# A change to a kernel

A Trainium2 kernel in raw Bass. Each change is traced through the code before it is run; then its result is given, and at the end why.

## The inputs

From the reference program:

~~~python
D_MODEL = 1024
BATCH = 1
SEQ = 128
DEPTH = 2
DEC_BATCH = 1
DEC_SEQ = 256
PAST_LEN = 128
GRID_W = 64
N_MIXERS = 2
EPS = 1e-6
N_MOD = 9
D_FF = 2816
FFN_RES = 0.5
D_RNN = 1280
RG_BLOCKS = 10
RG_BLOCK = D_RNN // RG_BLOCKS
CONV_W = 4
CONV_PAD_L = (CONV_W - 1) // 2
RG_C = 8.0
GLA_HEADS = 4
GLA_QK = D_MODEL // 2
GLA_V = D_MODEL
GLA_DK = GLA_QK // GLA_HEADS
GLA_DV = GLA_V // GLA_HEADS
GLA_RANK = 16
GLA_TAU = 16.0
GLA_CHUNK = 32
GLA_IN = 2 * GLA_QK + 2 * GLA_V + 2 * GLA_RANK
kernel_name = "hybrid_rglru_gla_diffusion_step"
~~~

The reference program's inputs, by name, type and shape:

~~~text
x_prompt: float32 [1, 128, 1024]
x_sample: float32 [1, 256, 1024]
c: float32 [1, 1024]
state_rglru: float32 [1, 1, 2, 1280]
state_gla: float32 [1, 1, 2, 4, 128, 256]
c_ctx: float32 [1024]
ada_w: float32 [2, 1024, 9216]
ada_b: float32 [2, 9216]
norm_g: float32 [2, 3, 1024]
ffn_w_in: float32 [2, 2, 1024, 5632]
ffn_w_out: float32 [2, 2, 2816, 1024]
rg_w_in: float32 [1, 1024, 2560]
rg_conv_w: float32 [1, 4, 1280]
rg_conv_b: float32 [1, 1280]
rg_w_a: float32 [1, 2, 10, 128, 128]
rg_b_a: float32 [1, 2, 1280]
rg_w_i: float32 [1, 2, 10, 128, 128]
rg_b_i: float32 [1, 2, 1280]
rg_lambda: float32 [1, 2, 1280]
rg_w_out: float32 [1, 1280, 1024]
gla_w_in: float32 [1, 1024, 3104]
gla_w_g2: float32 [1, 2, 16, 512]
gla_b_g: float32 [1, 2, 512]
gla_norm: float32 [1, 1024]
gla_w_out: float32 [1, 1024, 1024]
final_norm: float32 [1024]
~~~

## The kernel

This version passes the check below. Parts that the changes do not touch are left out, as marked.

~~~python
from contextlib import ExitStack
import numpy as np
import concourse.bass as bass
from concourse import mybir
F32 = mybir.dt.float32
F32R = mybir.dt.float32r
U8 = mybir.dt.uint8
ACT = mybir.ActivationFunctionType
ALU = mybir.AluOpType
P = 128
D = 1024
DC = D // P
TP, TS = 128, 256
T = TP + TS
# ... lines 15 to 19 left out
DF = 2816
FC = DF // P
DR = 1280
RC = DR // P
CW = 4
HEADS = 4
DV = 256
RANK = 16
TAU = 16.0
QSCALE = float(P) ** -0.5
NT = T // P
# ... lines 31 to 33 left out
XW = TP + 2 + TS
XGROUPS = [(0, TP, 0), (TP + 2, TS, 1)]
HALF = RC // 2
RING = 4
KH = FC // 2
WMAX = KH * P
# ... lines 40 to 45 left out
BASE, WIDTH, COUNT = {}, [], {}
for _name, _n, _w in PHASES:
    assert _n % RING == 0
    BASE[_name], COUNT[_name] = len(WIDTH), _n
    WIDTH += [_w] * _n
# ... lines 51 to 63 stand in the diff
                  ("conv_w", RC * CW), ("conv_b", RC), ("gate_b", 4 * RC), ("lam", 2 * RC), ("h0", 2 * RC),
                  ("gla_b", 2 * HEADS), ("gla_g", DC), ("wz", DC * 2 * RANK), ("ident", P)]:
    SMALL[_name] = (_at, _at + _w)
    _at += _w
SMALL_W = _at
def build(nc, d):
    ctx = ExitStack()
    def sb(name, shape, dt=F32, scope=None):
        return (scope or ctx).enter_context(nc.sbuf_tensor(name, shape, dt))
    def sem(name):
        return ctx.enter_context(nc.semaphore(name))
    with ctx:
        x = sb("x", [P, DC, T])
        raw = sb("raw", [P, RING, WMAX])
        w_hi_sb = sb("w_hi_sb", [P, RING, WMAX], F32R)
        w_lo_sb = sb("w_lo_sb", [P, RING, WMAX], F32R)
        ada_raw = sb("ada_raw", [P, ADA_RING, DC * P])
        small = sb("small", [P, SMALL_W])
# ... lines 82 to 88 stand in the diff
        eps = sb("eps", [P, 1])
        rgc = sb("rgc", [P, 12, 2 * RC])
        rg_state = sb("rg_state", [P, 2, RC])
        tmp_a = sb("tmp_a", [P, 2, XW])
        tmp_b = sb("tmp_b", [P, 2, XW])
        ss = sb("ss", [P, T])
        sq = sb("sq", [P, T])
# ... lines 96 to 99 left out
        h_hi = sb("h_hi", [P, DC, T], F32R, hbuf_scope)
        h_lo = sb("h_lo", [P, DC, T], F32R, hbuf_scope)
        ffn_scope = ExitStack()
        a_hi = sb("a_hi", [P, FC, T], F32R, ffn_scope)
        a_lo = sb("a_lo", [P, FC, T], F32R, ffn_scope)
# ... lines 105 to 115 left out
        qk = sb("qk", [P, HEADS, 2, T], F32, gla_scope)
        vt = sb("vt", [P, NT, HEADS * DV], F32, gla_scope)
        sr = sb("sr", [P, DC, T], F32, gla_scope)
        bcum = sb("bcum", [P, HEADS, 2, T], F32, gla_scope)
# ... lines 120 to 124 left out
        wg2 = sb("wg2", [2 * RANK, 2, HEADS * P], F32, gla_scope)
# ... lines 126 to 128 left out
        ga = sb("ga", [P, HALF, XW], F32, rgb_scope)
        gv = sb("gv", [P, HALF, XW], F32, rgb_scope)
# ... lines 131 to 137 left out
        extra = sb("extra", [P, 2 * D], F32, ctx)
# ... lines 139 to 142 left out
        mst = extra[:, 2 * DV:4 * DV].rearrange("p (a b) -> p a b", a=2)
        at = 4 * DV
# ... lines 145 to 157 stand in the diff
        bank += [ctx.enter_context(nc.psum_tensor(f"bank{i}", [P, 512], F32)) for i in (6, 7)]
# ... lines 159 to 161 left out
        def sm(name):
            a, b = SMALL[name]
            return small[:, a:b]
# ... lines 165 to 169 left out
        conv_b = sm("conv_b")
        lam = sm("lam")
# ... lines 172 to 178 stand in the diff
        s0 = ada_raw[:, :, :].rearrange("p a b -> p (a b)").rearrange("p (h d v) -> p h d v", h=HEADS, d=2)
# ... lines 180 to 189 left out
        w_used = sem("w_used")
        drained = sem("drained")
        ada_loaded = [sem(f"ada_loaded{s}") for s in range(ADA_RING)]
        ada_first_loaded = [sem(f"ada_first_loaded{s}") for s in range(RING)]
        ada_used = sem("ada_used")
        csil_ready = sem("csil_ready")
        ada_half = sem("ada_half")
        ada_by_dve = sem("ada_by_dve")
        turn_taken = sem("turn_taken")
        crow_loaded = sem("crow_loaded")
        crow_ready = sem("crow_ready")
        consts = sem("consts")
# ... lines 202 to 204 left out
        dve_seq = sem("dve_seq")
        act_seq = sem("act_seq")
# ... lines 207 to 213 left out
        hhi_ready = sem("hhi_ready")
        h_ready = sem("h_ready")
        silu_ready = sem("silu_ready")
        ahi_ready = sem("ahi_ready")
        a_ready = sem("a_ready")
# ... lines 219 to 231 left out
        rg_yc = sem("rg_yc")
        rg_yhi = sem("rg_yhi")
        rg_yready = sem("rg_yready")
        rgc_ready = sem("rgc_ready")
        gelu_ready = sem("gelu_ready")
        z_done = sem("z_done")
        z_copied = sem("z_copied")
        zz_done = sem("zz_done")
        sp_ready = sem("sp_ready")
        zz_drained = sem("zz_drained")
        b_ready = sem("b_ready")
# ... lines 243 to 251 left out
        rg_a = sem("rg_a")
        rg_a2 = sem("rg_a2")
# ... lines 254 to 271 left out
        oghi = sem("oghi")
        og_ready = sem("og_ready")
        class Seq:
            def __init__(self, eng, s):
                self.eng, self.s, self.n, self.i, self.per = eng, s, 0, None, 0
            def value(self):
                return self.n if self.i is None else self.i * self.per + self.n
            def mark(self, ins):
                ins.then_inc(self.s, 1)
                self.n += 1
            def wait(self):
                self.eng.wait_ge(self.s, self.value())
            def step(self, ins):
                self.mark(ins)
                self.wait()
# ... lines 287 to 293 left out
        def row_major(ap, q, n):
# ... lines 295 to 300 stand in the diff
        osum_ps = bank[1][:, T:T + HEADS * NT]
        diags = [diag[:, :, :], sq_last[:, :].rearrange("p (a b) -> p a b", a=NT)]
        block = ctx.enter_context(nc.Block())
        @block.sync
        def _(sp):
            def load_block(src, i, b):
                s = b % RING
                sp.dma_start(raw[:, s, 0:src.shape[2]],
                             src[bass.ds(RING * i + b, 1)].rearrange("a p k -> p (a k)")).then_inc(w_loaded[s], 16)
            def phase(name, src):
                base = BASE[name]
                start = 0 if base else 1
                with sp.Fori(start, COUNT[name] // RING) as i:
                    for b in range(RING):
                        sp.wait_ge(w_split, RING * i + (base + b - RING + 1))
                        load_block(src, i, b)
            sp.dma_start(small[:, :], d["small"]).then_inc(small_loaded, 16)
            sp.dma_start(extra[:, :], d["c_row"].to_broadcast([P, 2 * D])).then_inc(crow_loaded, 16)
            per = ADA_START // RING
# ... lines 320 to 339 stand in the diff
                phase(name, d[name])
                if name == "gla_qk":
                    sp.wait_ge(ada_used, 2 * ADA_PER_LAYER)
                    sp.dma_start(ada_raw[:, :, :].rearrange("p a b -> p (a b)"), d["s0"]).then_inc(s0_loaded, 16)
# ... lines 344 to 348 left out
            sp.wait_ge(out_done, 16 * DC)
            sp.wait_ge(state_out, 16 * (HEADS + 1))
        @block.gpsimd
        def _(pool):
            seq = Seq(pool, pool_seq)
            pool.memset(ones[:, :], 1.0).then_inc(consts, 1)
            pool.memset(eps[:, :], EPS).then_inc(consts, 1)
# ... lines 356 to 374 stand in the diff
            def sum_squares(q, ada=None, per=0):
# ... lines 376 to 379 left out
                for m in range(DC - 1):
# ... lines 381 to 390 left out
                    add = nc.gpsimd.tensor_tensor(ss[:, :], ss[:, :], sq[:, :], ALU.add)
                    if m == DC - 2:
                        add.then_inc(ss_ready, 1)
# ... lines 394 to 419 stand in the diff
                    pool.wait_ge(osum_done, hd)
                nc.gpsimd.tensor_tensor(ss[:, :], qk[:, hd, 0, :], qk[:, hd, 0, :], ALU.mult)
                nc.gpsimd.tensor_tensor(sq[:, :], qk[:, hd, 1, :], qk[:, hd, 1, :], ALU.mult).then_inc(osum, 1)
            for hd in range(HEADS):
                pool.wait_ge(b_ready, 2 * hd + 2)
# ... lines 425 to 447 left out
        def _(pe):
            def tile(out, slot, ks, hi, lo, start, stop, at=0):
                for j, k in enumerate(ks):
                    w = slice((at + j) * P, (at + j + 1) * P)
                    pe.matmul(out, w_hi_sb[:, slot, w], hi[k], start=start and j == 0, stop=False)
                    pe.matmul(out, w_hi_sb[:, slot, w], lo[k], start=False, stop=False)
                    last = pe.matmul(out, w_lo_sb[:, slot, w], hi[k], start=False,
                                     stop=stop and j == len(ks) - 1)
                return last
# ... lines 457 to 463 stand in the diff
                pe.wait_ge(sq_ready, q + 1)
                for t in range(NT):
                    tok = slice(t * P, (t + 1) * P)
# ... lines 467 to 491 stand in the diff
                        pe.wait_ge(w_split, RING * i + (base + b + 1))
                        tile(bank[b][:, 0:T], b, ks, *chunks, True, True).then_inc(w_used, 1)
            def ffn_out(f):
                base, n = BASE[f"ffn_out{f}"], COUNT[f"ffn_out{f}"]
                with pe.Fori(0, n // RING) as i:
                    for b in range(RING):
                        half, t = b % 2, b // 2
# ... lines 499 to 515 stand in the diff
                        last = pe.matmul(ada_ps[:, j, :], ada_first[:, n, k * P:(k + 1) * P], csil[:, k, :],
                                         start=k == 0, stop=k == DC - 1)
# ... lines 518 to 524 stand in the diff
            for b in range(4):
                pe.wait_ge(w_split, base + b + 1)
                for t in range(RC):
                    g = b * RC + t
                    m = (b // 2) * HALF + t // 2
                    if g >= RING:
# ... lines 531 to 550 stand in the diff
                pe.wait_ge(w_split, base + b + 1)
# ... lines 552 to 568 stand in the diff
                pe.wait_ge(w_split, base + b + 1)
                if b == 0:
                    pe.wait_ge(drained, base)
# ... lines 572 to 577 stand in the diff
                        pe.matmul(out, h_hi[:, b, tok], w_hi_sb[:, s, c], start=b == 0, stop=False)
                        pe.matmul(out, h_hi[:, b, tok], w_lo_sb[:, s, c], start=False, stop=False)
                        last = pe.matmul(out, h_lo[:, b, tok], w_hi_sb[:, s, c], start=False, stop=b == DC - 1)
                last.then_inc(w_used, 1)
# ... lines 582 to 668 left out
            for hd in range(HEADS):
                pe.wait_ge(odiag, hd + 1)
                if hd == 0:
                    pe.wait_ge(r_copied, DC)
# ... lines 673 to 679 stand in the diff
        def _(act):
            A = nc.scalar.activation
            seq = Seq(act, act_seq)
            def hi_of(n, i=None, per=0):
                s = n % RING
                off = 0 if i is None else i
                act.wait_ge(w_loaded[s], off * 16 + 16 * (n // RING + 1))
# ... lines 687 to 690 left out
            def ahead(n):
                if n + RING < BLOCKS:
                    hi_of(n + RING)
            def norm_stats(q):
                if q == 0:
                    act.wait_ge(x_loaded, 16)
                    act.wait_ge(consts, 2)
                else:
                    act.wait_ge(x_ready, DC * q)
                A(sq_last[:, :], x[:, DC - 1, :], ACT.Square).then_inc(sq_ready, 1)
                nc.scalar.preload_act_table_set("sqrt_and_others")
                act.wait_ge(sum_done, q + 1)
                A(rstd[:, 0:NT], sum_ps, ACT.Sqrt, bias=eps[:, :], scale=1.0 / D).then_inc(std_ready, 1)
            def norm_apply(q, tables):
                nc.scalar.preload_act_table_set(tables)
                layer, j = layer_of(q)
                for m in range(DC):
                    act.wait_ge(y_ready, DC * q + m + 1)
                    for t0, n, g in GROUPS:
                        shift = mod[:, layer, 3 * j * DC + m, g:g + 1]
                        last = A(col_major(h_hi[:, m, t0:t0 + n], q, n), row_major(tmp_a[:, m % 2, t0:t0 + n], q, n),
                                 ACT.Identity, bias=shift)
                    last.then_inc(hhi_ready, 1)
            def norm(q, tables):
                norm_stats(q)
                norm_apply(q, tables)
# ... lines 717 to 737 left out
            def only_weights(name):
                for b in range(COUNT[name]):
                    ahead(BASE[name] + b)
# ... lines 741 to 753 left out
            A(csil[:, :, :], csm, ACT.Silu).then_inc(csil_ready, 1)
            act.wait_ge(crow_loaded, 16)
            A(crow, crow, ACT.Silu).then_inc(crow_ready, 1)
# ... lines 757 to 763 stand in the diff
            act.wait_ge(masks_made, 1)
            norm_apply(0, "silu_and_others")
            ffn_in(0)
            A(rgc[:, 5, :], lam, ACT.Abs).then_inc(act_seq, 1)
            seq.n += 1
            seq.wait()
# ... lines 770 to 795 left out
            for b in range(4):
                half, dr = b // 2, b % 2
                for n in range(HALF):
# ... lines 799 to 803 left out
                    for kind, out in ((0, tmp_a[:, c % 2, :]), (1, gix[:, n, :])):
# ... lines 805 to 814 left out
                        A(out, bank[g % RING][:, 0:XW], ACT.Tanh, bias=rgc[:, kind, col],
                          scale=0.5).then_inc(gate_drained, 1)
                    act.wait_ge(gate_drained, b * RC + 2 * n + 1)
                    A(ga[:, n, :], tmp_a[:, c % 2, :], ACT.Exp, bias=rgc[:, 2, col],
                      scale=rgc[:, 2, col]).then_inc(rg_a, 1)
                    A(tmp_b[:, c % 2, :], tmp_a[:, c % 2, :], ACT.Tanh, bias=rgc[:, 4, col],
                      scale=rgc[:, 4, col]).then_inc(rg_act, 1)
# ... lines 822 to 825 left out
                act.wait_ge(rg_dve, (b + 1) * HALF)
                A(gv[:, :, :], gv[:, :, :], ACT.Sqrt, scale=0.25).then_inc(rg_sqrt, 1)
                if b < 3:
                    ahead(base + b)
# ... lines 830 to 841 stand in the diff
            ffn_in(2)
            only_weights("ffn_out2")
            act.wait_ge(x_ready, 4 * DC)
            act.dma_start(wg2[:, :, :], d["wg2"]).then_inc(wg2_loaded, 16)
            norm(4, "natural_log_exp_and_others")
# ... lines 847 to 866 stand in the diff
                    if l:
# ... lines 868 to 870 left out
                        A(e, e, ACT.Exp, scale=1.0 / TAU).then_inc(e_ready, 1)
# ... lines 872 to 921 left out
        def _(dve):
            V = nc.vector
            seq = Seq(dve, dve_seq)
            def lo_of(n, i=None):
                s = n % RING
                off = 0 if i is None else i
                w = WIDTH[n]
                dve.wait_ge(w_hi, off * RING + (n + 1))
                V.tensor_tensor(w_lo_sb[:, s, 0:w], raw[:, s, 0:w], w_hi_sb[:, s, 0:w].bitcast(F32),
                                ALU.subtract).then_inc(w_split, 1)
            def ahead(n):
                if n + RING < BLOCKS:
                    lo_of(n + RING)
            def take_mods(j0, j1, n, src=None):
                dve.wait_ge(ada_used, n)
                bias = ada_b[:, j0:j1].rearrange("p (j a) -> p j a", a=1).to_broadcast([P, j1 - j0, 2])
                out = mod_all[:, j0:j1, :]
                seq.step(V.tensor_tensor(out, out if src is None else src, bias, ALU.add))
# ... lines 940 to 947 left out
            def ada_at(first, b, i=None, per=0):
                n = first + b
                s = n % ADA_RING
                off = 0 if i is None else per * i
                dve.wait_ge(ada_loaded[s], (0 if i is None else i * (16 * per // ADA_RING))
                            + 16 * ((n - ADA_START) // ADA_RING + 1))
                ada_block(ada_raw[:, s, :], mod_all[:, n, :] if i is None else mod_turn[:, b, :],
                          off + (n - ADA_PE), ada_used, off + n)
            def make_gain(q):
                layer, j = layer_of(q)
                g = norm_g[:, q, :].rearrange("p (k a) -> p k a", a=1).to_broadcast([P, DC, 2])
                seq.step(V.scalar_tensor_tensor(gain[:, q, :, :], mod[:, layer, (3 * j + 1) * DC:(3 * j + 2) * DC, :],
                                                1.0, g, ALU.add, ALU.mult))
            def make_halfgate(f):
                layer, j = f // 2, 2 * (f % 2)
                seq.step(V.tensor_scalar(halfgate[:, f, :, :], mod[:, layer, (3 * j + 2) * DC:(3 * j + 3) * DC, :],
                                         0.5, None, ALU.mult))
            def norm_stats(q):
                dve.wait_ge(std_ready, q + 1)
                seq.step(V.reciprocal(rstd[:, 0:NT], rstd[:, 0:NT]))
# ... lines 968 to 975 stand in the diff
                if q == 6:
                    for m in range(DC):
                        V.scalar_tensor_tensor(y_out[:, m, :], x[:, m, :], final_g[:, m:m + 1], rinv,
                                               ALU.mult, ALU.mult).then_inc(h_ready, 1)
                    return
                layer, j = layer_of(q)
# ... lines 982 to 996 left out
                for m in range(DC):
                    if m + 1 < DC:
                        if m:
                            dve.wait_ge(h_ready, DC * q + m)
                        scaled(m + 1)
# ... lines 1002 to 1019 stand in the diff
                        pp = FC - 2 + p if i is None else p
# ... lines 1021 to 1025 left out
                        weights(0)
# ... lines 1027 to 1049 stand in the diff
                    turn(i)
                turn(None)
            def update_x(m, q, bk, scale_of):
                for t0, n, g in GROUPS:
                    last = V.scalar_tensor_tensor(row_major(x[:, m, t0:t0 + n], q, n),
                                                  col_major(bank[bk][:, t0:t0 + n], q, n), scale_of(m, g),
# ... lines 1056 to 1064 stand in the diff
                        update_x(m, None, m % 2, lambda m, g: halfgate[:, f, m, g:g + 1])
                        n_x[0] += 1
# ... lines 1067 to 1077 stand in the diff
                    dve.wait_ge(x_ready, n_x[0])
                    V.sem_inc(drained, 1)
                    ahead(base + b)
            def rg_constants():
# ... lines 1082 to 1088 stand in the diff
                seq.step(V.reciprocal(rgc[:, 10, :], rgc[:, 7, :]))
# ... lines 1090 to 1096 left out
                V.tensor_scalar(rgc[:, 0:2, :], sm("gate_b").rearrange("p (a b) -> p a b", a=2), 0.5, None,
                                ALU.mult).then_inc(rgc_ready, 1)
            n_x = [0]
            dve.wait_ge(small_loaded, 16)
            for n, j in enumerate(ADA_ORDER):
                if j >= ADA_PE:
                    if n < ADA_START // RING:
# ... lines 1104 to 1135 stand in the diff
                if b % 2 == 0:
# ... lines 1137 to 1140 left out
                    for k in range(1, CW):
                        ins = V.scalar_tensor_tensor(xc[:, m, :], xr[:, k:k + XW], conv_w[:, m, k:k + 1],
# ... lines 1143 to 1160 left out
            for b in range(4):
# ... lines 1162 to 1213 left out
                if dr == 0:
                    mm = slice(half * HALF, (half + 1) * HALF)
# ... lines 1216 to 1241 stand in the diff
                V.tensor_scalar(qk[:, b // 2, b % 2, :], bank[b % RING][:, 0:T], 1.0 if b % 2 else QSCALE, None,
                                ALU.mult).then_inc(drained, 1)
# ... lines 1244 to 1263 stand in the diff
            last.then_inc(bl_ready, 1)
# ... lines 1265 to 1364 left out
    pe_blocks = m_tiles(i["ada_w"][0][:, 0:ADA_PE * P])
    dve_blocks = np.swapaxes(i["ada_w"], 1, 2).reshape(2 * ADA_PER_LAYER, P, D)
    first = [pe_blocks[j] if j < ADA_PE else dve_blocks[j] for j in ADA_ORDER]
# ... lines 1368 to 1382 left out
    o["rg_out"] = m_tiles(i["rg_w_out"][0])
    w = i["gla_w_in"][0]
    qk = m_tiles(w[:, 0:1024]).reshape(2, HEADS, P, DC * P)
# ... lines 1386 to 1388 left out
    o["gla_out"] = m_tiles(i["gla_w_out"][0])
    o["s0"] = c_(i["state_gla"][0, 0].transpose(2, 1, 0, 3).reshape(P, HEADS * 2 * DV))
    g2 = np.zeros((2 * RANK, 2, HEADS * P), np.float32)
    for dr in range(2):
# ... lines 1393 to 1396 left out
    wz = w[:, 3072:3072 + 2 * RANK].reshape(DC, P, 2 * RANK).transpose(1, 0, 2)
# ... lines 1398 to 1422 left out
~~~

## The check

Each version is built for the chip and then run in the instruction-level simulator with its race detector on. The run must end, and the outputs must be finite and agree with the reference within bounds. A version can fail by a data race, a semaphore race, a deadlock, NaN or inf, wrong values, a read of memory that it has not written, or a refusal by the build. The simulator fills memory that was never written with NaN and refuses most reads of bytes that still belong to an earlier tile. The race detector takes semaphore waits and drains, with what follows from them, as order. Queue order serves between TensorE's matmuls and transposes, except in the row-tile case below; on another engine it does not order a compute instruction's write after an earlier compute instruction's read, whatever the distance. It also counts as data races, when nothing orders them, two engines on one PSUM bank and 32-partition quadrant, reads included; two matmuls from different row tiles of one tiling mode into one bank and quadrant; and two Pool instructions in which different Q7 cores both read or both write the same 16 partitions, the cores being counted from each operand's start partition. A wait on an engine's compute instruction covers its earlier compute instructions. Most reads of SBUF or PSUM bytes last written under another tensor's name are refused, padding included.

## Change 1, to the kernel above

~~~diff
--- before.py
+++ after.py
@@ -51,13 +51,13 @@
 BLOCKS = len(WIDTH)
 ADA_PER_LAYER = N_MOD * DC
 ADA_START = 2 * DC
-ADA_IN = [2 * FC, FC, FC]
-ADA_OUT = [2 * DC, 2 * DC, DC]
-assert ADA_START + sum(ADA_IN) + sum(ADA_OUT) == 2 * ADA_PER_LAYER
+ADA_IN = FC + 2
+ADA_OUT = 2 * DC
+ADA_MIX = DC
+assert ADA_START + 3 * (ADA_IN + ADA_OUT) + ADA_MIX == 2 * ADA_PER_LAYER
 ADA_PE = 6
 ADA_ORDER = [0, 1, 6, 7, 2, 8, 9, 10, 3, 4, 11, 12, 5, 13, 14, 15]
 ADA_RING = 2
-A_READY0 = 2
 SMALL = {}
 _at = 0
 for _name, _w in [("c", 2 * DC), ("ada_b", 2 * ADA_PER_LAYER), ("norm_g", 6 * DC), ("final_g", DC),
@@ -82,7 +82,7 @@
         csil = sb("csil", [P, DC, 2])
         mod_all = sb("mod_all", [P, 2 * ADA_PER_LAYER, 2])
         mod = mod_all[:, :, :].rearrange("p (l j) c -> p l j c", l=2)
-        mod_turn = sb("mod_turn", [P, RING, 2])
+        mod_turn = sb("mod_turn", [P, 2, 2])
         gain = sb("gain", [P, 6, DC, 2])
         halfgate = sb("halfgate", [P, 4, DC, 2])
         ones = sb("ones", [P, P])
@@ -145,13 +145,12 @@
         bl = extra[:, at:at + 4 * HEADS].rearrange("p (h j) -> p h j", h=HEADS)
         ebl = extra[:, at + 4 * HEADS:at + 6 * HEADS].rearrange("p (h j) -> p h j", h=HEADS)
         at += 6 * HEADS
-        zt = extra[:, at:at + NT * 2 * RANK].rearrange("p (a b) -> p a b", a=NT)
-        at += NT * 2 * RANK
         zT = extra[0:2 * RANK, at:at + T]
         masks = sb("masks", [P, NLEV, P], U8, ctx)
         reset = sb("reset", [P, T], F32, ctx)
-        wz_hi = sb("wz_hi", [P, DC, 2 * RANK], F32R, ctx)
-        wz_lo = sb("wz_lo", [P, DC, 2 * RANK], F32R, ctx)
+        WZ = (DC - 1) * 2 * RANK + P
+        wz_hi = sb("wz_hi", [P, WZ], F32R, ctx)
+        wz_lo = sb("wz_lo", [P, WZ], F32R, ctx)
         bank = [ctx.enter_context(nc.psum_tensor(f"bank{i}", [P, 512], F32)) for i in range(4)]
         wide = ctx.enter_context(nc.psum_tensor("wide", [P, 1024], F32))
         bank += [wide[:, 0:512], wide[:, 512:1024]]
@@ -172,7 +171,7 @@
         h0 = sm("h0").rearrange("p (d m) -> p d m", d=2)
         gla_b = sm("gla_b").rearrange("p (d h) -> p d h", d=2)
         gla_g = sm("gla_g")
-        wz = sm("wz").rearrange("p (k z) -> p k z", k=DC)
+        wz = small[:, SMALL["wz"][0]:SMALL["wz"][0] + WZ]
         ident = sm("ident")
         hb = rgc[:, 0:2, :]
         cc, cc2, ncc = rgc[:, 2, :], rgc[:, 3, :], rgc[:, 4, :]
@@ -295,6 +294,8 @@
             if q == 4 and n == TS:
                 return ap.rearrange("p (r w) -> p r w", r=ROWS)
             return ap
+        ZZ_AT = [(0, 1, 2, 3), (4, 5), (6, 7), ()]
+        zz_tmp = [tmp_a[:, 0, 0:T], tmp_a[:, 1, 0:T], ss[:, :], sq[:, :]]
         V_BANKS = [0, 1, 2, 3, 6, 7]
         TURN_AT, STATE_AT, OUT_AT, SUM_AT = [8, 10, 12, 14], [9, 11, 13, 15], [10, 12, 14], [12, 14]
         score_buf = [tmp_b[:, 0, 0:T], tmp_b[:, 1, 0:T], scores[:, :]]
@@ -320,20 +321,18 @@
             for s in range(RING):
                 if s == 1:
                     sp.dma_start(x[:, :, :], d["x"]).then_inc(x_loaded, 16)
-                if s == RING - 1:
-                    for b in range(RING):
-                        load_block(d["ffn_in"][0], 0, b)
                 sp.dma_start(ada_first[:, per * s:per * s + per, :],
                              d["ada_w"][per * s:per * s + per].rearrange("a p k -> p a k")
                              ).then_inc(ada_first_loaded[s], 16)
+            for b in range(RING):
+                load_block(d["ffn_in"][0], 0, b)
             phase("ffn_in0", d["ffn_in"][0])
             phase("ffn_out0", d["ffn_out"][0])
             for name in ("rg_in", "rg_gates", "rg_out"):
                 phase(name, d[name])
+            sp.wait_ge(rg_yc, RC)
+            sp.dma_start(extra[:, :], d["c_row"].to_broadcast([P, 2 * D])).then_inc(crow_loaded, 16)
             for f in (1, 2):
-                if f == 1:
-                    sp.wait_ge(rg_yc, RC)
-                    sp.dma_start(extra[:, :], d["c_row"].to_broadcast([P, 2 * D])).then_inc(crow_loaded, 16)
                 phase(f"ffn_in{f}", d["ffn_in"][f])
                 phase(f"ffn_out{f}", d["ffn_out"][f])
             for name in ("gla_qk", "gla_v", "gla_r", "gla_out"):
@@ -356,19 +355,14 @@
             pool.memset(reset[:, :], 1.0).then_inc(consts, 1)
             pool.wait_ge(consts, 3)
             pool.memset(reset[:, :].rearrange("p (n t) -> p n t", t=P)[:, :, 0:1], 0.0).then_inc(consts, 1)
-            pool.sem_inc(a_ready, A_READY0)
-            def ada_run(first, n, beside=None):
-                per = n // (FC // 2)
-                with pool.Fori(0, FC // 2) as i:
-                    for b in range(per):
-                        s = b % ADA_RING
-                        pool.wait_ge(ada_used, per * i + (first + b - ADA_RING + 1))
+            def ada_run(first, n):
+                with pool.Fori(0, n // ADA_RING) as i:
+                    for b in range(ADA_RING):
+                        pool.wait_ge(ada_used, ADA_RING * i + (first + b - ADA_RING + 1))
                         pool.wait_ge(consts, 1)
-                        pool.dma_start(ada_raw[:, s, :],
-                                       d["ada_w"][bass.ds(per * i + (first + b), 1)].rearrange("a p k -> p (a k)")
-                                       ).then_inc(ada_loaded[s], 16)
-                        if beside is not None and b % 2:
-                            beside(i, b // 2)
+                        pool.dma_start(ada_raw[:, b, :],
+                                       d["ada_w"][bass.ds(ADA_RING * i + (first + b), 1)].rearrange("a p k -> p (a k)")
+                                       ).then_inc(ada_loaded[b], 16)
             def ada_load(n):
                 pool.wait_ge(ada_used, n - ADA_RING + 1)
                 pool.dma_start(ada_raw[:, n % ADA_RING, :], d["ada_w"][n]).then_inc(ada_loaded[n % ADA_RING], 16)
@@ -394,26 +388,19 @@
                     else:
                         seq.step(add)
             sum_squares(0)
-            def low_parts(i, p):
-                pool.wait_ge(ahi_ready, i * 2 + (p + 1))
-                pool.wait_ge(consts, 1)
-                lo, hi = (b[:, bass.ds(i * 2 + p, 1), :].rearrange("p a t -> p (a t)") for b in (a_lo, a_hi))
-                nc.gpsimd.tensor_tensor(lo, tmp_a[:, p, 0:T], hi.bitcast(F32), ALU.subtract).then_inc(a_ready, 1)
             n_ada = ADA_START
-            ada_run(n_ada, ADA_IN[0], low_parts)
-            n_ada += ADA_IN[0]
-            sum_squares(1, n_ada, ADA_OUT[0] // DC)
-            n_ada += ADA_OUT[0]
-            for c in range(2 * RC):
-                pool.wait_ge(rg_a, c + 1)
-                n = c % HALF
-                nc.gpsimd.tensor_tensor(gv[:, n, :], ga[:, n, :], ga[:, n, :], ALU.mult).then_inc(rg_a2, 1)
-            sum_squares(2)
-            for f in (1, 2):
-                ada_run(n_ada, ADA_IN[f])
-                n_ada += ADA_IN[f]
-                sum_squares(f + 2, n_ada, ADA_OUT[f] // DC)
-                n_ada += ADA_OUT[f]
+            for f in (0, 1, 2):
+                ada_run(n_ada, ADA_IN)
+                n_ada += ADA_IN
+                sum_squares(f + 1 if f == 0 else f + 2, n_ada, ADA_OUT // DC)
+                n_ada += ADA_OUT
+                if f == 0:
+                    for c in range(2 * RC):
+                        pool.wait_ge(rg_a, c + 1)
+                        n = c % HALF
+                        nc.gpsimd.tensor_tensor(gv[:, n, :], ga[:, n, :], ga[:, n, :], ALU.mult).then_inc(rg_a2, 1)
+                    sum_squares(2, n_ada, ADA_MIX // DC)
+                    n_ada += ADA_MIX
             def squares(hd):
                 pool.wait_ge(o_copied, hd + 1)
                 if hd:
@@ -457,7 +444,7 @@
             h_chunks = ([h_hi[:, k, :] for k in range(DC)], [h_lo[:, k, :] for k in range(DC)])
             a_chunks = ([a_hi[:, k, :] for k in range(FC)], [a_lo[:, k, :] for k in range(FC)])
             y_chunks = ([xc_hi[:, k, 0:T] for k in range(RC)], [xc_lo[:, k, 0:T] for k in range(RC)])
-            def norm(q):
+            def norm_sums(q):
                 pe.wait_ge(ss_ready, q + 1)
                 if q == 0:
                     pe.wait_ge(consts, 1)
@@ -467,25 +454,33 @@
                     pe.matmul(sum_ps[:, t:t + 1], ss[:, tok], ones[:, 0:1], start=True, stop=False)
                     last = pe.matmul(sum_ps[:, t:t + 1], sq_last[:, tok], ones[:, 0:1], start=False, stop=True)
                 last.then_inc(sum_done, 1)
+            def norm(q):
+                if q:
+                    norm_sums(q)
                 pe.wait_ge(diag_ready, q + 1)
                 pe.matmul(rinv, ones[:, :], diag[:, :, :].rearrange("p a b -> p (a b)"), start=True,
                           stop=True).then_inc(rinv_ready, 1)
-            def arriving(base, ks, chunks, ready, n0):
+            def arriving(base, ks, chunks, hi_ready, ready, n0):
                 for b in range(RING):
                     pe.wait_ge(w_split, base + b + 1)
                 early = 5
                 for k in range(early):
+                    w = slice(k * P, (k + 1) * P)
+                    pe.wait_ge(hi_ready, n0 + k + 1)
+                    for b in range(RING):
+                        pe.matmul(bank[b][:, 0:T], w_hi_sb[:, b, w], chunks[0][k], start=k == 0, stop=False)
+                        pe.matmul(bank[b][:, 0:T], w_lo_sb[:, b, w], chunks[0][k], start=False, stop=False)
                     pe.wait_ge(ready, n0 + k + 1)
                     for b in range(RING):
-                        tile(bank[b][:, 0:T], b, [k], *chunks, k == 0, False, k)
+                        pe.matmul(bank[b][:, 0:T], w_hi_sb[:, b, w], chunks[1][k], start=False, stop=False)
                 pe.wait_ge(ready, n0 + len(ks))
                 for b in range(RING):
                     tile(bank[b][:, 0:T], b, ks[early:], *chunks, False, True, early).then_inc(w_used, 1)
-            def one_tile_blocks(name, chunks, ks, ready, n0):
+            def one_tile_blocks(name, chunks, ks, hi_ready, ready, n0):
                 base, n = BASE[name], COUNT[name]
                 if base:
                     pe.wait_ge(drained, base)
-                arriving(base, ks, chunks, ready, n0)
+                arriving(base, ks, chunks, hi_ready, ready, n0)
                 with pe.Fori(1, n // RING) as i:
                     for b in range(RING):
                         pe.wait_ge(drained, RING * i + (base + b - RING + 1))
@@ -499,17 +494,19 @@
                         if half == 0:
                             pe.wait_ge(drained, RING * i + (base + b - 2))
                         if b == 1:
-                            pe.wait_ge(a_ready, A_READY0 + FC * (f + 1))
+                            pe.wait_ge(a_ready, FC * (f + 1))
                         pe.wait_ge(w_split, RING * i + (base + b + 1))
                         tile(bank[t][:, 0:T], b, range(KH * half, KH * half + KH), *a_chunks,
                              half == 0, half == 1).then_inc(w_used, 1)
             def ffn(f, q):
                 norm(q)
-                one_tile_blocks(f"ffn_in{f}", h_chunks, range(DC), h_ready, DC * q)
-                pe.wait_ge(a_ready, A_READY0 + FC * f + KH)
+                one_tile_blocks(f"ffn_in{f}", h_chunks, range(DC), hhi_ready, h_ready, DC * q)
+                pe.wait_ge(a_ready, FC * f + KH)
                 ffn_out(f)
             pe.wait_ge(csil_ready, 1)
             for n, j in enumerate(ADA_ORDER):
+                if n == ADA_START - ADA_START // RING:
+                    norm_sums(0)
                 if j < ADA_PE:
                     pe.wait_ge(ada_first_loaded[n * RING // ADA_START], 16)
                     for k in range(DC):
@@ -518,7 +515,7 @@
                     last.then_inc(ada_used, 1)
             ffn(0, 0)
             norm(1)
-            one_tile_blocks("rg_in", h_chunks, range(DC), h_ready, DC)
+            one_tile_blocks("rg_in", h_chunks, range(DC), hhi_ready, h_ready, DC)
             base = BASE["rg_gates"]
             pe.wait_ge(drained, base)
             pe.wait_ge(xc_ready, RC)
@@ -531,20 +528,18 @@
                         pe.wait_ge(gate_drained, g - RING + 1)
                     last = tile(bank[g % RING][:, 0:XW], b, [0], [xc_hi[:, m, :]], [xc_lo[:, m, :]], True, True, t)
                     last.then_inc(w_used if t == RC - 1 else gate_done, 1)
-            one_tile_blocks("rg_out", y_chunks, range(RC), rg_yready, 0)
+            one_tile_blocks("rg_out", y_chunks, range(RC), rg_yhi, rg_yready, 0)
             ffn(1, 2)
             ffn(2, 3)
             norm(4)
             base = BASE["gla_qk"]
             pe.wait_ge(drained, base)
-            arriving(base, range(DC), h_chunks, h_ready, DC * 4)
-            for t in range(NT):
-                out = bank[4][:, t * 2 * RANK:(t + 1) * 2 * RANK]
-                tok = slice(t * P, (t + 1) * P)
-                for k in range(DC):
-                    pe.matmul(out, h_hi[:, k, tok], wz_hi[:, k, :], start=k == 0, stop=False)
-                    pe.matmul(out, h_hi[:, k, tok], wz_lo[:, k, :], start=False, stop=False)
-                    last = pe.matmul(out, h_lo[:, k, tok], wz_hi[:, k, :], start=False, stop=k == DC - 1)
+            arriving(base, range(DC), h_chunks, hhi_ready, h_ready, DC * 4)
+            for k in range(DC):
+                w = slice(2 * RANK * k, 2 * RANK * k + P)
+                pe.matmul(bank[4][:, 0:T], wz_hi[:, w], h_hi[:, k, :], start=k == 0, stop=False)
+                pe.matmul(bank[4][:, 0:T], wz_hi[:, w], h_lo[:, k, :], start=False, stop=False)
+                last = pe.matmul(bank[4][:, 0:T], wz_lo[:, w], h_hi[:, k, :], start=False, stop=k == DC - 1)
             last.then_inc(z_done, 1)
             for b in range(RING, DC):
                 pe.wait_ge(drained, base + b - RING + 1)
@@ -552,17 +547,12 @@
                 tile(bank[b % RING][:, 0:T], b % RING, range(DC), *h_chunks, True, True).then_inc(w_used, 1)
                 if b == RING:
                     pe.wait_ge(z_copied, 1)
-                    for t in range(NT):
-                        last = pe.transpose(bank[5][0:2 * RANK, t * P:(t + 1) * P], zt[:, t, :], ident)
-                    last.then_inc(z_done, 1)
-                    pe.wait_ge(z_copied, 2)
                     pe.wait_ge(wg2_loaded, 16)
-                hd = b - RING
-                for dr in range(2):
-                    u = 2 * hd + dr
-                    if u >= 2:
-                        pe.wait_ge(zz_drained, u - 1)
-                    pe.matmul(bank[4 + dr][:, 0:T], wg2[:, dr, hd * P:(hd + 1) * P], zT, start=True,
+                for u in ZZ_AT[b - RING]:
+                    hd, dr = u // 2, u % 2
+                    if u >= 4:
+                        pe.wait_ge(zz_drained, u - 3)
+                    pe.matmul(bank[4 + u % 4][:, 0:T], wg2[:, dr, hd * P:(hd + 1) * P], zT, start=True,
                               stop=True).then_inc(zz_done, 1)
             def value_block(b):
                 base = BASE["gla_v"]
@@ -572,6 +562,8 @@
                 s = b % RING
                 for t in range(NT):
                     tok = slice(t * P, (t + 1) * P)
+                    if b == 0 and t == NT - 1:
+                        pe.wait_ge(zz_drained, 2 * HEADS)
                     for half in range(2):
                         out = bank[V_BANKS[2 * t + half]][:, :]
                         c = slice(512 * half, 512 * half + 512)
@@ -673,7 +665,7 @@
                     pe.wait_ge(u_copied, HEADS)
                 pe.matmul(bank[hd][:, 0:T], ones[:, :], diags[hd % 2].rearrange("p a b -> p (a b)"), start=True,
                           stop=True).then_inc(obc, 1)
-            one_tile_blocks("gla_out", h_chunks, range(DC), og_ready, 0)
+            one_tile_blocks("gla_out", h_chunks, range(DC), oghi, og_ready, 0)
             ffn(3, 5)
             norm(6)
         @block.scalar
@@ -757,7 +749,7 @@
             norm_stats(0)
             for n in range(RING):
                 hi_of(n)
-            A(wz_hi[:, :, :], wz, ACT.Copy).then_inc(csil_ready, 1)
+            A(wz_hi[:, :], wz, ACT.Copy).then_inc(csil_ready, 1)
             act.dma_start(mask_in, d["masks"]).then_inc(masks_loaded, 16)
             act.wait_ge(masks_loaded, 16)
             A(masks[:, :, :], mask_in.rearrange("p (a b) -> p a b", a=NLEV), ACT.Copy).then_inc(masks_made, 1)
@@ -830,12 +822,10 @@
             for m in range(HALF, RC):
                 y_hi(m)
             act.dma_start(d["rg_state"], rg_state[:, :, :]).then_inc(state_out, 16)
-            only_weights("rg_out")
-            norm_stats(2)
-            nc.scalar.preload_act_table_set("silu_and_others")
             act.wait_ge(crow_loaded, 32)
             A(crow, crow, ACT.Silu).then_inc(crow_ready, 1)
-            norm_apply(2, "silu_and_others")
+            only_weights("rg_out")
+            norm(2, "silu_and_others")
             ffn_in(1)
             only_weights("ffn_out1")
             norm(3, "silu_and_others")
@@ -847,20 +837,28 @@
             for b in range(RING):
                 ahead(BASE["gla_qk"] + b)
             act.wait_ge(z_done, 1)
-            A(zt, bank[4][:, 0:NT * 2 * RANK].rearrange("p (a b) -> p a b", a=NT), ACT.Copy).then_inc(z_copied, 1)
-            act.wait_ge(z_done, 2)
-            A(zT, bank[5][0:2 * RANK, 0:T], ACT.Copy).then_inc(z_copied, 1)
-            for u in range(2 * HEADS):
-                hd, dr = u // 2, u % 2
-                act.wait_ge(zz_done, u + 1)
-                if u >= 2:
-                    act.wait_ge(b_ready, u - 1)
-                t = tmp_a[:, dr, 0:T]
-                seq.step(A(t, bank[4 + dr][:, 0:T], ACT.Abs, bias=gla_b[:, dr, hd:hd + 1]))
-                seq.step(A(t, t, ACT.Exp, scale=-1.0))
-                A(t, t, ACT.Ln, bias=1.0).then_inc(sp_ready, 1)
-                if dr:
-                    ahead(BASE["gla_qk"] + RING + hd)
+            A(zT, bank[4][0:2 * RANK, 0:T], ACT.Copy).then_inc(z_copied, 1)
+            for b in range(RING, DC):
+                n = BASE["gla_qk"] + b
+                act.wait_ge(w_used, n + 1)
+                act.wait_ge(drained, n)
+                A(qk[:, b // 2, b % 2, :], bank[b % RING][:, 0:T], ACT.Copy,
+                  scale=1.0 if b % 2 else QSCALE).then_inc(drained, 1)
+                ahead(n)
+                for u0 in ZZ_AT[b - RING][::2]:
+                    made = seq.value()
+                    for u in (u0, u0 + 1):
+                        act.wait_ge(zz_done, u + 1)
+                        if u >= 4:
+                            act.wait_ge(b_ready, u - 3)
+                        seq.mark(A(zz_tmp[u % 4], bank[4 + u % 4][:, 0:T], ACT.Abs,
+                                   bias=gla_b[:, u % 2, u // 2:u // 2 + 1]))
+                    for u in (u0, u0 + 1):
+                        act.wait_ge(act_seq, made + 1 + u % 2)
+                        seq.mark(A(zz_tmp[u % 4], zz_tmp[u % 4], ACT.Exp, scale=-1.0))
+                    for u in (u0, u0 + 1):
+                        act.wait_ge(act_seq, made + 3 + u % 2)
+                        A(zz_tmp[u % 4], zz_tmp[u % 4], ACT.Ln, bias=1.0).then_inc(sp_ready, 1)
             for s in range(2 * DC):
                 for n in (2 * s, 2 * s + 1):
                     hd, l = divmod(n, NLEV + 1)
@@ -968,8 +966,17 @@
                 V.tensor_tensor(diag[:, :, :], ident.rearrange("p (a b) -> p a b", a=1).to_broadcast([P, NT, P]),
                                 rstd[:, 0:NT].rearrange("p (a b) -> p a b", b=1).to_broadcast([P, NT, P]),
                                 ALU.mult).then_inc(diag_ready, 1)
-            def norm(q):
+            def norm(q, first=None, n=0):
                 norm_stats(q)
+                if first is not None:
+                    take_mods(first, first + n, first + n)
+                if q == 2:
+                    make_gain(2)
+                if q == 3:
+                    make_halfgate(2)
+                if q == 4:
+                    make_gain(5)
+                    make_halfgate(3)
                 norm_apply(q)
             def norm_apply(q):
                 dve.wait_ge(rinv_ready, q + 1)
@@ -1002,18 +1009,15 @@
                     low(m)
             def ffn_in(f, ada=None):
                 base = BASE[f"ffn_in{f}"]
-                per = 0 if ada is None else ADA_IN[f] // (FC // 2)
+                per = 2
                 def ada_part(i, b):
-                    if i is None:
-                        ada_at(ada + ADA_IN[f] - per, b)
-                        return
                     if b == 0:
                         dve.wait_ge(turn_taken, i + (FC // 2 * f + 1))
                     ada_at(ada, b, i, per)
                     if b == per - 1:
                         dve.wait_ge(ada_used, per * i + (ada + per))
                         V.tensor_copy(mod_all[:, bass.ds(per * i + ada, per), :],
-                                      mod_turn[:, 0:per, :]).then_inc(turn_taken, 1)
+                                      mod_turn[:, :, :]).then_inc(turn_taken, 1)
                 def turn(i):
                     off = 0 if i is None else i
                     for p in range(2):
@@ -1027,23 +1031,18 @@
                         dve.wait_ge(silu_ready, off * 2 + (FC * f + pp + 1))
                         dve.wait_ge(w_used, off * RING + (base + 2 * pp + 2))
                         dve.wait_ge(w_split, off * RING + min(base + 2 * pp + RING + 1, BLOCKS))
-                        if f == 0:
-                            dve.wait_ge(a_ready, off * 2 + (A_READY0 + pp - 1))
                         V.tensor_tensor(tmp_a[:, p, 0:T], tmp_b[:, p, 0:T], bank[2 * p + 1][:, 0:T],
                                         ALU.mult).then_inc(drained, 2)
                         weights(1)
-                        if per and i is not None:
-                            ada_part(i, per // 2 * p)
-                        if f:
-                            dve.wait_ge(ahi_ready, off * 2 + (FC * f + pp + 1))
-                            at = slice(pp, pp + 1) if i is None else bass.ds(i * 2 + p, 1)
-                            lo, hi = (b[:, at, :].rearrange("p a t -> p (a t)") for b in (a_lo, a_hi))
-                            V.tensor_tensor(lo, tmp_a[:, p, 0:T], hi.bitcast(F32), ALU.subtract).then_inc(a_ready, 1)
-                        if per == 4 and i is not None:
-                            ada_part(i, 2 * p + 1)
-                    if i is None:
-                        for b in range(per):
-                            ada_part(i, b)
+                        if ada is not None and i is not None:
+                            ada_part(i, p)
+                        dve.wait_ge(ahi_ready, off * 2 + (FC * f + pp + 1))
+                        at = slice(pp, pp + 1) if i is None else bass.ds(i * 2 + p, 1)
+                        lo, hi = (b[:, at, :].rearrange("p a t -> p (a t)") for b in (a_lo, a_hi))
+                        V.tensor_tensor(lo, tmp_a[:, p, 0:T], hi.bitcast(F32), ALU.subtract).then_inc(a_ready, 1)
+                    if ada is not None and i is None:
+                        for b in range(ADA_IN - (FC - 2)):
+                            ada_at(ada + FC - 2, b)
                 if ada is not None:
                     V.sem_inc(turn_taken, 1)
                 with dve.Fori(0, FC // 2 - 1) as i:
@@ -1056,9 +1055,10 @@
                                                   row_major(x[:, m, t0:t0 + n], q, n), ALU.mult, ALU.add)
                 last.then_inc(x_ready, 1)
             def ffn_out(f, ada=None):
-                per = 0 if ada is None else ADA_OUT[f] // DC
                 base = BASE[f"ffn_out{f}"]
                 for b in range(2 * DC):
+                    if ada is not None:
+                        ada_at(ada, b)
                     if b % 2:
                         m = b // 2
                         dve.wait_ge(w_used, base + b + 1)
@@ -1067,11 +1067,11 @@
                         dve.wait_ge(x_ready, n_x[0])
                         V.sem_inc(drained, 2)
                     ahead(base + b)
-                    if per == 2 or (per and b % 2):
-                        ada_at(ada, b * per // 2)
-            def mixer_out(name, layer, q):
+            def mixer_out(name, layer, q, ada=None):
                 base = BASE[name]
                 for b in range(DC):
+                    if ada is not None:
+                        ada_at(ada, b)
                     dve.wait_ge(w_used, base + b + 1)
                     update_x(b, q, b % RING, lambda m, g: mod[:, layer, 5 * DC + m, g:g + 1])
                     n_x[0] += 1
@@ -1082,7 +1082,7 @@
                 dve.wait_ge(rgc_ready, 1)
                 V.tensor_scalar(rgc[:, 7, :], rgc[:, 6, :], 1.0, None, ALU.add).then_inc(rgc_ready, 1)
                 dve.wait_ge(csil_ready, 2)
-                seq.step(V.tensor_tensor(wz_lo[:, :, :], wz, wz_hi[:, :, :].bitcast(F32), ALU.subtract))
+                seq.step(V.tensor_tensor(wz_lo[:, :], wz, wz_hi[:, :].bitcast(F32), ALU.subtract))
                 dve.wait_ge(rgc_ready, 3)
                 seq.step(V.tensor_scalar(rgc[:, 9, :], rgc[:, 7, :], -1.0, None, ALU.add))
                 seq.step(V.tensor_tensor(rgc[:, 9, :], rgc[:, 6, :], rgc[:, 9, :], ALU.subtract))
@@ -1104,32 +1104,28 @@
                         dve.wait_ge(crow_ready, 1)
                     dve.wait_ge(ada_first_loaded[n * RING // ADA_START], 16)
                     ada_block(ada_first[:, n, :], mod_all[:, j, :], j - ADA_PE, ada_by_dve, j - ADA_PE or None)
-                if n == 11:
-                    norm_stats(0)
-                    for b in range(RING):
-                        lo_of(b)
+            norm_stats(0)
             dve.wait_ge(ada_by_dve, ADA_START - ADA_PE)
             V.sem_inc(ada_used, ADA_START - ADA_PE)
             take_mods(0, ADA_PE, ADA_START, ada_ps)
             take_mods(ADA_PE, ADA_START, ADA_START)
             make_gain(0)
+            for b in range(RING):
+                lo_of(b)
             norm_apply(0)
             n_ada = ADA_START
             ffn_in(0, n_ada)
-            take_mods(n_ada, n_ada + ADA_IN[0], n_ada + ADA_IN[0])
-            n_ada += ADA_IN[0]
+            take_mods(n_ada, n_ada + ADA_IN, n_ada + ADA_IN)
+            n_ada += ADA_IN
             make_halfgate(0)
             make_gain(1)
             rg_constants()
             ffn_out(0, n_ada)
-            take_mods(n_ada, n_ada + ADA_OUT[0], n_ada + ADA_OUT[0])
-            n_ada += ADA_OUT[0]
-            make_gain(2)
-            make_halfgate(1)
             for j in range(2):
                 last = V.memset(xpad[:, j, :], 0.0)
             seq.step(last)
-            norm(1)
+            norm(1, n_ada, ADA_OUT)
+            n_ada += ADA_OUT
             base = BASE["rg_in"]
             for b in range(2 * RC):
                 m = b // 2
@@ -1216,26 +1212,20 @@
                     dve.wait_ge(rg_scanned, (half + 1) * HALF)
                     V.tensor_copy(rg_state[:, dr, mm], yf[:, :, TP - 1])
             V.sem_inc(drained, 4)
-            mixer_out("rg_out", 0, 1)
-            norm(2)
             dve.wait_ge(crow_ready, 2)
+            mixer_out("rg_out", 0, 1, n_ada)
+            norm(2, n_ada, ADA_MIX)
+            n_ada += ADA_MIX
             for f in (1, 2):
-                if f == 2:
-                    norm(3)
                 ffn_in(f, n_ada)
-                take_mods(n_ada, n_ada + ADA_IN[f], n_ada + ADA_IN[f])
-                n_ada += ADA_IN[f]
+                take_mods(n_ada, n_ada + ADA_IN, n_ada + ADA_IN)
+                n_ada += ADA_IN
+                make_gain(f + 2)
                 if f == 1:
-                    make_gain(3)
-                    make_halfgate(2)
-                else:
-                    make_gain(4)
+                    make_halfgate(1)
                 ffn_out(f, n_ada)
-                take_mods(n_ada, n_ada + ADA_OUT[f], n_ada + ADA_OUT[f])
-                n_ada += ADA_OUT[f]
-            make_gain(5)
-            make_halfgate(3)
-            norm(4)
+                norm(f + 2, n_ada, ADA_OUT)
+                n_ada += ADA_OUT
             dve.wait_ge(consts, 4)
             def take_qk(b):
                 dve.wait_ge(w_used, BASE["gla_qk"] + b + 1)
@@ -1244,20 +1234,26 @@
             for b in range(RING):
                 take_qk(b)
                 ahead(BASE["gla_qk"] + b)
-            for hd in range(HEADS):
-                take_qk(RING + hd)
-                ahead(BASE["gla_qk"] + RING + hd)
-                for dr in range(2):
-                    u = 2 * hd + dr
-                    dve.wait_ge(sp_ready, u + 1)
-                    lg = tmp_b[:, dr, 0:T]
-                    V.tensor_scalar(lg, bank[4 + dr][:, 0:T], gla_b[:, dr, hd:hd + 1], 0.0, ALU.add,
-                                    ALU.min).then_inc(zz_drained, 1)
-                    dve.wait_ge(zz_drained, u + 1)
-                    seq.step(V.tensor_tensor(lg, lg, tmp_a[:, dr, 0:T], ALU.subtract))
-                    back = slice(None, None, -1) if dr else slice(None)
-                    V.tensor_tensor_scan(bcum[:, hd, dr, back], reset[:, :], lg[:, back], 0.0, ALU.mult,
-                                         ALU.add).then_inc(b_ready, 1)
+            for b in range(RING, DC):
+                ahead(BASE["gla_qk"] + b)
+                for u0 in ZZ_AT[b - RING][::2]:
+                    hd = u0 // 2
+                    if hd:
+                        dve.wait_ge(b_ready, u0)
+                    for dr in range(2):
+                        dve.wait_ge(sp_ready, u0 + dr + 1)
+                        V.tensor_scalar(tmp_b[:, dr, 0:T], bank[4 + (u0 + dr) % 4][:, 0:T], gla_b[:, dr, hd:hd + 1],
+                                        0.0, ALU.add, ALU.min).then_inc(zz_drained, 1)
+                    made = seq.value()
+                    for dr in range(2):
+                        dve.wait_ge(zz_drained, u0 + dr + 1)
+                        lg = tmp_b[:, dr, 0:T]
+                        seq.mark(V.tensor_tensor(lg, lg, zz_tmp[(u0 + dr) % 4], ALU.subtract))
+                    for dr in range(2):
+                        dve.wait_ge(dve_seq, made + dr + 1)
+                        back = slice(None, None, -1) if dr else slice(None)
+                        V.tensor_tensor_scan(bcum[:, hd, dr, back], reset[:, :], tmp_b[:, dr, 0:T][:, back],
+                                             0.0, ALU.mult, ALU.add).then_inc(b_ready, 1)
             dve.wait_ge(b_ready, 2 * HEADS)
             for j, (dr, t) in enumerate(((0, P - 1), (1, 0), (0, 2 * P - 1), (1, 2 * P))):
                 last = V.tensor_scalar(bl[:, :, j], bcum[:, :, dr, t], 1.0 / TAU, None, ALU.mult)
~~~

### Trace

1. Hunks in order.
- Constants: ADA_IN=24, ADA_OUT=16, ADA_MIX=8; A_READY0 removed. `mod_turn` becomes [P,2,2].
- `zt` removed; `wz_hi`/`wz_lo` become flat [P,352]; `wz` is a 352-column view of `small`. `ZZ_AT` and `zz_tmp` are new.
- SP: ffn_in loads come after the ada_first loads; the c_row reload stays between rg_out and ffn1.
- Pool: `ada_run` loses its low parts; `sum_squares(2)` now loads 8 blocks.
- PE: `norm_sums(0)` moves before n=12; `arriving` starts on hi parts; z is one group of wide matmuls; zz uses banks 4 to 7; value block 0 gains a wait.
- ACT: `crow` Silu is earlier; ACT drains qk blocks 4 to 7; zz work is paired.
- DVE: ada blocks are redistributed, `take_mods` moves into `norm`, the low parts return, zz is paired.

2. Block counts. 16+3·(24+16)+8=144. DVE starts at 16, 40, 56, 64, 88, 104, 128, 144; Pool steps alike. All starts are even, so `n % 2` equals Pool's slot `b`. `ada_run(16,24)`: block 16 waits ada_used≥15, block 28 waits 27, block 39 waits 38, each meaning block n-2 is used. `s0` waits 144, which is reached.

3. DVE `ffn_in`: ten looped turns take 20 blocks; the last turn takes 24-20=4 through `ada_at(ada + FC - 2, b)`. `turn_taken`: f=0 gives 1, then i=0 waits 1 and i=9 waits 10; f ends at 11. f=1 adds 1 and waits 12. Closed.

4. Are modulations ready before use? gain1 uses 32..39, taken with 16..39. Mixer gate 40..47 and shift2 48..55 come in `norm(1)`. gain2 56..63 comes in `norm(2)`. gain3 80..87 and halfgate1 64..71 follow ffn_in1. halfgate2 88..95 comes in `norm(3)`. gain4 104..111 follows ffn_in2. gain5 128..135 and halfgate3 136..143 come in `norm(4)`. The layer-1 mixer gate 112..119 is taken with 104..127. ACT reads shifts only after `y_ready`, later on DVE than `take_mods`. Closed.

5. Can `ada_at` before `update_x` deadlock with Pool? Block b=1 is now needed before the first `x_ready` of a phase. The order of loads and waits in `sum_squares` is left out. The earlier version already needed block 0 before the first x_ready, so some load precedes that wait. Grouped loading by `per` serves both blocks; ring slots are free, since block 1 waits only for an earlier phase's block. No cycle shows.

6. xpad memset now precedes `take_mods`. If xpad lies over `crow`, are ada reads finished? After ada block 15, DVE runs `update_x` and `dve.wait_ge(x_ready, n_x[0])`; that covers its earlier reads. Closed.

7. Low parts on DVE: does writing `tmp_a[:, p]` follow the last low read? The wait `w_split ≥ base+2pp+5` is met by this turn's `weights(0)`, later on DVE than the previous turn's subtract, so it covers it. ACT's read is covered by `ahi_ready`. `a_ready` now counts 22 per f, and PE waits `FC*(f+1)`.

8. crow reload. ACT waits crow_loaded 32 before `only_weights("rg_out")`; SP needs rg_out blocks 0..3 split and `rg_yc` 10. PE's `arriving` needs those splits before any rg_out use, and `mixer_out` waits on that use, so the splits lie earlier in both engines' programs. rg_yc precedes y_hi. No cycle. DVE waits `crow_ready` 2 before the first ada block.

9. wz: 7·32+128=352 columns; `small` places wz (256) then ident (128), all loaded by one DMA. Stationary slice k=7 is 224..351, in range. Output rows 0..31 use columns 32k..32k+31, exactly chunk k; the other rows are finite and unread. `zT` takes rows 0:32. Operand kinds match the other F32R matmuls.

10. Space: x 12288, weights 67584, ada_raw 8192, small 2984, h 24576, a 67584, extra 8192, tmps 6176, ss/sq/sq_last 4608, diag 1536, masks 896 (NLEV 7 from `divmod`), reset 1536, wz 2816, mod_all 1152, rgc 960, gain/halfgate 640, ones 512, csil 64, rg_state 80, mod_turn 16, eps 4. Sum 212396, against about 208 KiB in the Trainium skill's SBUF page. rstd and padding take perhaps 200 bytes. It fits narrowly; growth is 752 bytes.

11. qk drains on ACT. b=4 waits w_used base+5 and drained ≥ base+4, which is DVE's fourth drain. ACT then makes base+5..base+8. PE's tiles 4..7 wait base+1..base+4. PE's value block waits base+8, so later drains follow. No mixed increments.

12. zz trips. u=0..3 go to banks 4..7 after `z_copied`. u=4 waits zz_drained 1; ACT's Abs waits b_ready 1, after DVE's subtract read of zz_tmp[0]. u=7 waits zz_drained 4 and b_ready 4. ACT Exp waits made+1/made+2, Ln made+3/made+4; marks match. DVE's tmp_b rewrite waits `b_ready ≥ u0`. ACT and DVE read a bank in turn through `sp_ready`. ss and sq were last read before `sum_done` of q=4, which ACT awaited. Bank 6/7 reuse for t=2 waits zz_drained 8. Closed.

13. Readers of qk[3,1]: ACT's b=7 copy follows its last Ln, so b_ready 8 does not cover it. PE is covered by `drained`; a consumer of a later ACT exponent is covered too. Pool's lines after `b_ready` are left out; nothing printed there reads unrotated qk.

14. `arriving` on hi: drained base is awaited first. Counts `DC*q+k+1` match hhi_ready; rg_yhi and oghi start at 0. For gla_out, oghi 1 comes earlier than og_ready 1, and banks 0..3 held the `obc` results. Whether all their readers precede the drained count or oghi is in omitted lines; open, not shown as a fault.

15. `norm_sums(0)` at n=12: one ada matmul (j=5) follows while ACT may read sum_ps. A collision needs ada_ps and sum_ps in one bank; those definitions are left out. The group itself is complete, so accumulation is safe. DVE's norm_stats(0) after its ada loop, then take_mods, then lo_of, makes no cycle.

16. Weighing: no printed line fails. The riskiest new access, ACT's Abs into `ss`, is closed by `sum_done` and `b_ready`. Residual doubt is a PSUM bank race in steps 14 and 15. The forecast is a pass.

Verdict before the run: it passes the check (chance of passing: 71 in 100).

### Result

The version passed the check.

## Why change 1 passed

A near version failed with a data race:

~~~text
PsumBankConflict: PSUM bank conflict (core 0): PE WRITE(bank6) and the earlier DVE READ(bank6) both use PSUM bank 6, partitions 0-31, and nothing orders them: the earlier instruction is DVE instruction #1440 and engine PE is only synchronized with DVE instructions through #1431.
[cut]
~~~

From that version to this one:

~~~diff
--- before.py
+++ after.py
@@ -563,4 +563,6 @@
                 for t in range(NT):
                     tok = slice(t * P, (t + 1) * P)
+                    if b == 0 and t == NT - 1:
+                        pe.wait_ge(zz_drained, 2 * HEADS)
                     for half in range(2):
                         out = bank[V_BANKS[2 * t + half]][:, :]
~~~

The tightest new reuse is PSUM bank 6. `zz_tmp` pairs with `bank[4 + u % 4]`, so u=2 and u=6 now land in bank 6, and `V_BANKS = [0, 1, 2, 3, 6, 7]` gives bank 6 to value block 0 at t=2.

Nothing else printed covers the u=6 DVE read. `drained` at the value base comes from ACT's b=7 copy, which follows ACT's own work on u=6 and u=7. Through ACT's `b_ready` wait at u=7, that reaches only DVE's fourth scan. The first value block's weight split precedes all zz work on DVE.

The near version lacked `pe.wait_ge(zz_drained, 2 * HEADS)`. Its message has PE writing bank 6 after DVE read #1440, with PE synchronized only through #1431. If #1431 is the u=3 scan, one split, two reads, two subtracts, two scans and another split make #1440 the u=6 read. The message does not name u, so that identification is likely.

With the wait, PE needs all eight `zz_drained` marks. The check forbids two engines unordered on one bank and quadrant; the Trainium skill's PSUM page calls simultaneous access a hardware error. Before the change zz used only banks 4 and 5, outside `V_BANKS`. No chip run was made.

The trace in hindsight. The forecast was right. Step 12 decided it: "Bank 6/7 reuse for t=2 waits zz_drained 8" is the near version's missing line. Step 16 ranked the `ss` write as riskier, but that access is closed too. 

The recount agrees: 144 ada blocks, 352 wz columns, 212396 bytes, 752 bytes of growth. Steps 5, 6, 13, 14 and 15 rested in part on left-out lines: Pool's load order, the place of `xpad`, later `qk` readers, the `obc` readers and the `ada_ps`/`sum_ps` banks. The pass settles those doubts for the simulator's check, though not for a chip.

To carry over. When scratch results spread over more PSUM banks, list the next user of each added bank and check that its wait covers the last reader on every engine. Here `drained` covered ACT's reads but left DVE's u=6 read open.
